# A change to a kernel

A Trainium2 kernel in Tile. Each change is traced through the code before it is run; then its result is given, and at the end why.

## The inputs

From the reference program:

~~~python
D_MODEL = 1024
BATCH = 1
SEQ = 512
DEPTH = 1
DEC_BATCH = 8
DEC_SEQ = 1
PAST_LEN = 4096
PAGE_SIZE = 128
D_CONV_A = D_MODEL
K_A = 3
EXPAND = 2
D_INNER = EXPAND * D_MODEL
HEAD_DIM = 64
N_HEADS = D_INNER // HEAD_DIM
N_GROUPS = 4
HEADS_PER_GROUP = N_HEADS // N_GROUPS
D_STATE = 128
K_B = 4
CHUNK = 128
D_XBC = D_INNER + 2 * N_GROUPS * D_STATE
D_FF = 4 * D_MODEL
EPS = 1e-6
_SECTION_WIDTHS = [D_CONV_A, D_CONV_A, D_CONV_A, D_INNER, D_XBC, N_HEADS, D_MODEL, D_MODEL]
SPLIT_POINTS = [int(v) for v in np.cumsum(_SECTION_WIDTHS)[:-1]]
D_IN_PROJ = int(sum(_SECTION_WIDTHS))
kernel_name = 'hybrid_shortconv_ssd_decoder_step'
_drawn_inputs = setup_inputs
def setup_inputs(seed: int = 0) -> dict:
    key = jax.random.key(seed)
    ks = jax.random.split(key, 32)
    f32 = jnp.float32
    def nrm(k, shape, scale):
        return jax.random.normal(k, shape, f32) * scale
    Ld = DEPTH
    dt0 = jnp.exp(jax.random.uniform(ks[10], (Ld, N_HEADS), f32, math.log(1e-3), math.log(1e-1)))
    return {
        'x_prompt': nrm(ks[0], (BATCH, SEQ, D_MODEL), 1.0),
        'x_sample': nrm(ks[1], (DEC_BATCH, DEC_SEQ, D_MODEL), 1.0),
        'c_prompt': nrm(ks[2], (BATCH, D_MODEL), 1.0),
        'c_sample': nrm(ks[3], (DEC_BATCH, D_MODEL), 1.0),
        'state_shortconv': nrm(ks[4], (Ld, DEC_BATCH, K_A - 1, D_CONV_A), 1.0),
        'state_ssm_conv': nrm(ks[5], (Ld, DEC_BATCH, K_B - 1, D_XBC), 1.0),
        'state_ssm': nrm(ks[6], (Ld, DEC_BATCH, N_HEADS, HEAD_DIM, D_STATE), 0.5),
        'w_ada': nrm(ks[7], (Ld, D_MODEL, 6 * D_MODEL), 0.5 * D_MODEL ** -0.5),
        'b_ada': nrm(ks[8], (Ld, 6 * D_MODEL), 0.02),
        'norm1_g': 1.0 + nrm(ks[9], (Ld, D_MODEL), 0.05),
        'w_in': nrm(ks[11], (Ld, D_MODEL, D_IN_PROJ), D_MODEL ** -0.5),
        'conv_a_w': nrm(ks[12], (Ld, K_A, D_CONV_A), K_A ** -0.5),
        'w_a_out': nrm(ks[13], (Ld, D_CONV_A, D_MODEL), D_CONV_A ** -0.5),
        'conv_b_w': nrm(ks[14], (Ld, K_B, D_XBC), K_B ** -0.5),
        'conv_b_b': nrm(ks[15], (Ld, D_XBC), 0.02),
        'dt_bias': dt0 + jnp.log(-jnp.expm1(-dt0)),
        'a_log': jnp.log(jax.random.uniform(ks[16], (Ld, N_HEADS), f32, 1.0, 16.0)),
        'd_skip': 1.0 + nrm(ks[17], (Ld, N_HEADS), 0.1),
        'ssm_norm_g': 1.0 + nrm(ks[18], (Ld, D_INNER), 0.05),
        'w_b_out': nrm(ks[19], (Ld, D_INNER, D_MODEL), D_INNER ** -0.5),
        'w_o': nrm(ks[20], (Ld, D_MODEL, D_MODEL), D_MODEL ** -0.5),
        'norm2_g': 1.0 + nrm(ks[21], (Ld, D_MODEL), 0.05),
        'w_mlp1': nrm(ks[22], (Ld, D_MODEL, D_FF), D_MODEL ** -0.5),
        'w_mlp2': nrm(ks[23], (Ld, D_FF, D_MODEL), D_FF ** -0.5),
        'norm_f_g': 1.0 + nrm(ks[24], (D_MODEL,), 0.05),
    }
def setup_inputs(seed=0):
    import zlib
    import numpy as np
    out = dict(_drawn_inputs(seed))
    spreads = {}
    factors = {'d_skip': 7.04, 'ssm_norm_g': 6.596, 'norm2_g': 3.544}
    for name, (base, spread) in spreads.items():
        noise = np.random.default_rng([zlib.crc32(name.encode()), seed]).standard_normal(out[name].shape)
        drawn = base * np.exp(spread * noise) if base else spread * noise
        out[name] = __import__('jax').numpy.asarray(drawn.astype(out[name].dtype))
    for name, factor in factors.items():
        out[name] = (out[name] * factor).astype(out[name].dtype)
    return out
~~~

## The kernel

This version passes the check below. Parts that the changes do not touch are left out, as marked.

~~~python
from contextlib import ExitStack
import concourse.bass as bass
import concourse.tile as tile
from concourse import mybir
from concourse._compat import with_exitstack
from concourse.masks import make_identity, make_upper_triangular
F32 = mybir.dt.float32
F32R = mybir.dt.float32r
BF16 = mybir.dt.bfloat16
AF = mybir.ActivationFunctionType
ALU = mybir.AluOpType
AX = mybir.AxisListType
PSUM = bass.MemoryType.PSUM
DRAM = bass.MemoryType.DRAM
P = 128
D = 1024
KT = D // P
NP = 512
NS = 8
T = NP + NS
TH = T // 2
PART = ((256, 520), (0, 256))
PART_C = ((2, 3, 4), (0, 1))
NC = NP // P
# ... lines 25 to 27 left out
SLOT = 530
NSLOT = 63
EPS = 1e-6
PLAN = {'silu': [5, 10],
# ... lines 32 to 34 left out
 'state': [15, 21],
# ... lines 36 to 38 left out
 'split': [3, 3],
 'evac': 0,
 'order': {'scan3': 2, 'scan2': 5, 'scan1': 5, 'scan_w': -2, 'scan_m': 5},
# ... lines 42 to 52 left out
 'scale': [22, 37, 45, 55],
# ... lines 54 to 60 left out
 'last': [0, 2]}
# ... lines 62 to 64 left out
def tile_hybrid_step(
    ctx: ExitStack,
    tc: tile.TileContext,
    x_prompt, x_sample, c_prompt, c_sample, state_shortconv, state_ssm_conv, state_ssm,
    w_ada, b_ada, norm1_g, w_in, conv_a_w, w_a_out, conv_b_w, conv_b_b, dt_bias, a_log,
    d_skip, ssm_norm_g, w_b_out, w_o, norm2_g, w_mlp1, w_mlp2, norm_f_g,
    y_prompt, y_sample, nsc_prompt, nbc_prompt, nss_prompt, nsc_sample, nbc_sample, nss_sample,
):
    nc = tc.nc
    x_prompt, x_sample = x_prompt[0], x_sample.rearrange("b l d -> (b l) d")
    w_ada, w_in, w_a_out, w_b_out = w_ada[0], w_in[0], w_a_out[0], w_b_out[0]
    w_o, w_mlp1, w_mlp2 = w_o[0], w_mlp1[0], w_mlp2[0]
    V, S, G, PE, SY = nc.vector, nc.scalar, nc.gpsimd, nc.tensor, nc.sync
    cp = ctx.enter_context(tc.tile_pool(name="cp", bufs=1))
    wp = ctx.enter_context(tc.tile_pool(name="wp", bufs=3))
    ap = ctx.enter_context(tc.tile_pool(name="ap", bufs=NSLOT))
    sp = ctx.enter_context(tc.tile_pool(name="sp", bufs=4))
    pp = ctx.enter_context(tc.tile_pool(name="pp", bufs=2, space=PSUM))
    dp = ctx.enter_context(tc.tile_pool(name="dp", bufs=1, space=DRAM))
    ctx.enter_context(tc.manual_schedule(engines={
        mybir.EngineType.PE, mybir.EngineType.Activation, mybir.EngineType.DVE, mybir.EngineType.SP,
        mybir.EngineType.Pool}))
    uid = [0]
    def nm(s):
        uid[0] += 1
        return f"{s}_{uid[0]}"
    def const(shape, name, dtype=F32):
        return cp.tile(shape, dtype, name=name, tag=name)
    def act(name, dtype=F32):
        return ap.tile([P, SLOT], dtype, name=nm(name), tag="act", bufs=NSLOT)
    def pre(name):
        return ap.tile([P, SLOT], F32, name=nm(name), tag="pre", bufs=3)
    def small(shape, name):
        return sp.tile(shape, F32, name=nm(name), tag="small", bufs=4)
    def aux(name):
        return pp.tile([P, 512], F32, name=nm(name), tag="aux", bufs=4)
    def mmtile(name):
        return pp.tile([P, 2, 512], F32, name=nm(name), tag="mm", bufs=2)
    def halves(ap_):
        return ap_.rearrange("p (h c) -> p h c", h=2)
    def chunks(ap_):
        return ap_.rearrange("p (c q) -> p c q", c=NC)
    def tt(out, in0, in1, op):
        V.tensor_tensor(out=out, in0=in0, in1=in1, op=op)
    def stt(out, in0, scalar, in1, op0=ALU.mult, op1=ALU.add):
        V.scalar_tensor_tensor(out=out, in0=in0, scalar=scalar, in1=in1, op0=op0, op1=op1)
    def ts_(out, in0, s1, s2=None, op0=ALU.mult, op1=ALU.add):
        if s2 is None:
            V.tensor_scalar(out=out, in0=in0, scalar1=s1, scalar2=None, op0=op0)
        else:
            V.tensor_scalar(out=out, in0=in0, scalar1=s1, scalar2=s2, op0=op0, op1=op1)
    def a_copy(out, in_, func=AF.Copy, **kw):
        S.activation(out=out, in_=in_, func=func, **kw)
    def mm(out, lhsT, rhs, start=True, stop=True):
        PE.matmul(out, lhsT=lhsT, rhs=rhs, start=start, stop=stop)
    xa = {}
    def load_xa(c, h):
        xa[c, h] = t = act("xa")
        src = x_prompt[c * P:(c + 1) * P] if c < NC else x_sample
        SY.dma_start(out=t[0:P if c < NC else NS, 0:512], in_=src[:, h * 512:(h + 1) * 512])
    for c in range(2):
        load_xa(c, 0)
    cl = wp.tile([P, KT, 256], F32, name="cl", tag="w", bufs=3).rearrange("p k n -> p (k n)")
    SY.dma_start(out=cl[0:1, 0:D], in_=c_prompt)
    SY.dma_start(out=cl[1:9, 0:D], in_=c_sample)
    for c, h in ((2, 0), (3, 0), (4, 0), (4, 1), (0, 1), (1, 1), (2, 1), (3, 1)):
        load_xa(c, h)
    ident = const([P, P], "ident")
    make_identity(nc, ident)
    cT = const([P, KT, 32], "cT")
    ssq = const([P, 5, 2], "ssq")
    G.memset(cT, 0.0)
    G.memset(ssq, 1.0)
    pw0, pw1, pw2 = act("pw"), act("pw"), act("pw")
    p1, p2, sta, stb = pw0[:, 0:P], pw0[:, P:2 * P], pw2[:, 0:P], pw2[:, P:2 * P]
    r0 = 0
    P1 = {}
    for keys, src, n in ((("b_ada",), b_ada[0].rearrange("(n p) -> n p", p=P), 48),
                         (("n1",), norm1_g[0].rearrange("(n p) -> n p", p=P), 8),
                         (("cbb",), conv_b_b[0].rearrange("(n p) -> n p", p=P), 24),
# ... lines 145 to 147 left out
        G.dma_start(out=p1[r0:r0 + n * len(keys), :], in_=src)
        for key in keys:
            P1[key] = r0
            r0 += n
    G.dma_start(out=p2[0:96, :], in_=conv_b_w[0].rearrange("k (n p) -> (k n) p", p=P))
    ones = const([P, P], "ones")
    G.memset(ones, 1.0)
    tri = const([P, P], "tri")
    make_upper_triangular(nc, tri, val=1.0, diag=True)
    wdt = act("wdt")[:, 0:256].rearrange("p (k n) -> p k n", n=32)
    G.dma_start(out=wdt, in_=w_in[:, C_DT:C_DT + 32].rearrange("(k p) n -> p k n", p=P))
    bc_rows = state_ssm_conv[0].rearrange("b k (t p) -> (b k t) p", p=P)
    G.dma_start(out=pw1[:, 0:384].rearrange("r (g p) -> r g p", p=P),
                in_=bc_rows[0:384].rearrange("(g r) p -> r g p", r=P))
    G.dma_start(out=pw1[0:120, 384:512], in_=bc_rows[384:504])
    G.dma_start(out=stb[0:72, :], in_=bc_rows[504:576])
    G.dma_start(out=sta, in_=state_shortconv[0].rearrange("b k (t p) -> (b k t) p", p=P))
    bias_h = const([P, 32], "bias_h")
    G.dma_start(out=bias_h, in_=dt_bias.partition_broadcast(P).rearrange("q o h -> q (o h)"))
    alog_h = const([P, 32], "alog_h")
    G.dma_start(out=alog_h, in_=a_log.partition_broadcast(P).rearrange("q o h -> q (o h)"))
    dsk_h = const([P, 32], "dsk_h")
    G.dma_start(out=dsk_h, in_=d_skip.partition_broadcast(P).rearrange("q o h -> q (o h)"))
    dtt = const([P, 5, 32], "dtt")
    G.memset(dtt, 0.0)
    wd = [act("wd", F32R)[:, 0:512].rearrange("p (k n) -> p k n", n=P) for _ in range(2)]
    for i in range(2):
# ... lines 175 to 198 stand in the diff
            ps2 = aux("padt")
            PE.transpose(ps2[:, 0:P], ms, ident)
            view = ps2[:, 0:P].rearrange("p (j r) -> p j r", j=4)
            for i, prm in enumerate(prms):
                m = const([P, 2, 9], f"mod_{prm}_{blk}")
                tt(m, view[:, 2 * i:2 * i + 2, 0:9],
                   par("b_ada", 8 * prm + 2 * blk, 2).unsqueeze(2).to_broadcast([P, 2, 9]), ALU.add)
                if gkey and prm in (1, 4):
                    stt(m, m, 1.0, par(gkey, 2 * blk, 2).unsqueeze(2).to_broadcast([P, 2, 9]), ALU.add, ALU.mult)
                mod[prm, blk] = m
        return rest
    def mp(prm, k):
        return mod[prm, k // 2][:, k % 2, 0:1]
    def msm(prm, k):
        return mod[prm, k // 2][:, k % 2, 1:9]
    wins, tiles, splits, rests = [], {}, {}, []
    hooks, mid, end = {}, 1, 3
    mats = {"in": w_in, "a": w_a_out, "b": w_b_out, "o": w_o, "m1": w_mlp1, "m2": w_mlp2}
    def win(mat, r0, c0, i, xs, evac=None, first=True, last=True, n1=TH):
        wins.append(((mat, r0, c0), i, xs, evac, first, last, n1))
    def load_w(key):
        if key not in tiles:
            mat, r0, c0 = key
            t = wp.tile([P, KT, 256], F32, name=nm("wt"), tag="w", bufs=3)
            SY.dma_start(out=t, in_=mats[mat][r0:r0 + D, c0:c0 + 256].rearrange("(k p) n -> p k n", p=P))
            tiles[key] = t
    def split_w(n):
        key, i = wins[n][0:2]
        src = tiles[key][:, :, i * P:(i + 1) * P]
        hi = wp.tile([P, KT, P], F32R, name=nm("wh"), tag="wh", bufs=3)
        lo = wp.tile([P, KT, P], F32R, name=nm("wl"), tag="wl", bufs=3)
# ... lines 230 to 236 stand in the diff
    def product_part(ps, n, ks, h):
        hi, lo = splits[n]
        xs, first, last = wins[n][2](), *wins[n][4:6]
        c0, c1 = PART[h]
        for k in ks:
            xh, xl = xs[k]
            for i, (w_, x_) in enumerate(((hi, xh), (hi, xl), (lo, xh))):
                mm(ps[:, 0, 0:c1 - c0], w_[:, k, :], x_[:, c0:c1], first and k == 0 and i == 0,
                   last and k == KT - 1 and i == 2)
    def product(ps, n, ks):
        hi, lo = splits[n]
        xs, first, last, n1 = wins[n][2](), *wins[n][4:7]
        for k in ks:
            xh, xl = xs[k]
            for i, (w_, x_) in enumerate(((hi, xh), (hi, xl), (lo, xh))):
                for h in range(2):
# ... lines 253 to 258 stand in the diff
        a_copy(hi[:, 0:n], v[:, 0:n])
        tt(lo[:, 0:n], v[:, 0:n], hi.bitcast(F32)[:, 0:n], ALU.subtract)
        return hi, lo
# ... lines 262 to 269 stand in the diff
    bexp = const([P, NS, NPAIR], "bexp")
    cexp = const([P, NS, NPAIR], "cexp")
    szs = const([P, NPAIR, NS], "szs")
    mst = const([P, 10, KT], "mst")
    xbc, szt = {}, {}
    ct, btok, cbm = {}, {}, {}
    ys = [None] * NPAIR
    def xbc_evac(ps, w, t):
# ... lines 278 to 286 stand in the diff
        xbc[t] = cv
        def finish():
            stt(cv[:, NP:T], raw[:, NP:T], par2[:, 72 + t:73 + t], pb[:, t, :])
            a_copy(cv[:, 0:T], cv[:, 0:T], AF.Silu)
            if t < 16:
                V.tensor_copy(out=xs_all[:, :, t], in_=cv[:, NP:T])
            else:
                g, dst = t % 4, bexp if t < 20 else cexp
                V.tensor_copy(out=dst[:, :, 4 * g:4 * g + 4], in_=cv[:, NP:T].unsqueeze(2).to_broadcast([P, NS, 4]))
        if t < 16:
            e = t % 2
            for key, f, args in (("silu", finish, ()), ("tok", scan1, (t,)), ("state", scan2, (t,)), ("out", scan3, (t,))):
                at(PLAN[key][e], w - e, f, *args)
        else:
            at(PLAN["bc_silu"][w > 4], w, finish)
            if t >= 20:
                at(PLAN["bc"][w > 4], w, bc_group, t - 20)
    def bc_group(g):
        bt, ct_ = xbc.pop(16 + g), xbc.pop(20 + g)
        pt, pcb = aux("pbt"), aux("pcb")
        for c in range(NC):
            cs = slice(c * P, (c + 1) * P)
            PE.transpose(pt[:, cs], bt[:, cs], ident)
            mm(pcb[:, cs], bt[:, cs], ct_[:, cs])
# ... lines 311 to 314 left out
    def scan_w(j):
        st = scan[j] = {}
        pab = [aux("pab") for _ in range(2)]
        for h in range(2):
            mm(pab[h], selb[:, 2 * j + h:2 * j + h + 1].to_broadcast([96, P]), at3)
        e2 = st["e2"] = act("e2")
        segs = st["seg"] = [act("seg") for _ in range(2)]
        for h in range(2):
            hd, rows, sv = 2 * j + h, slice(64 * h, 64 * h + 64), chunks(segs[h][:, 0:NP])
            tt(sv, chunks(pab[h]), acs[:, :, hd:hd + 1].to_broadcast([P, NC, P]), ALU.subtract)
            G.affine_select(out=sv, in_=sv, pattern=[[0, NC], [1, P]], compare_op=ALU.is_ge, fill=-1e30,
# ... lines 326 to 332 left out
    def scan1(j):
        hv, xT_, st = slice(2 * j, 2 * j + 2), xbc[j], scan[j]
        ptx = aux("ptx")
        for c in range(NC):
            PE.transpose(ptx[:, c * P:(c + 1) * P], xT_[:, c * P:(c + 1) * P], ident)
        pv = ptx.rearrange("p (c h e) -> p c h e", c=NC, h=2)
        for key, f in (("xdec", dd), ("xdt", dtt)):
            st[key] = act(key)
            tt(st[key][:, 0:NP].rearrange("p (c h e) -> p c h e", c=NC, h=2), pv,
               f[:, 0:NC, hv].unsqueeze(3).to_broadcast([P, NC, 2, 64]), ALU.mult)
    def scan2(j):
        g, st = j // 4, scan[j]
        pst = aux("pst")
        for c in range(NC):
            cs = slice(c * P, (c + 1) * P)
            mm(pst[:, cs], btok[g][:, cs], st["xdec"][:, cs])
# ... lines 349 to 354 left out
    def scan3(j):
        g, st, xT_, sz = j // 4, scan.pop(j), xbc.pop(j), szt.pop(j)
        hc, e2 = st["hc"], st["e2"]
        pyd, pyo = aux("pyd"), aux("pyo")
        for c in range(NC):
            cs = slice(c * P, (c + 1) * P)
            for h in range(2):
                mm(pyd[64 * h:64 * h + 64, cs], st["xdt"][:, c * P + 64 * h:c * P + 64 * h + 64], st["seg"][h][:, cs])
        for c in range(1, NC):
            cs = slice(c * P, (c + 1) * P)
            mm(pyo[:, cs], hc[:, (c - 1) * P:c * P], ct[g][:, cs])
        PE.transpose(pyo[:, 0:P], hc[:, 3 * P:4 * P], ident)
# ... lines 367 to 369 left out
        hf = sp.tile([P, P], F32, name=nm("hf"), tag="hf", bufs=2)
        a_copy(hf, pyo[:, 0:P])
        tt(y[:, P:NP], y[:, P:NP], e2[:, 0:384], ALU.add)
        tt(y[:, 0:NP], y[:, 0:NP], sz[:, 0:NP], ALU.mult)
        ys[j] = y
        at(end, cur[0] + 1, lambda: SY.dma_start(
            out=nss_prompt[0, 0, 2 * j:2 * j + 2].rearrange("h p n -> (h p) n"), in_=hf))
    def z_evac(ps, w, j):
        t = act("sz")
        a_copy(halves(t[:, 0:T]), ps[:, :, 0:TH], AF.Silu)
        V.tensor_copy(out=szs[:, j, :], in_=t[:, NP:T])
        szt[j] = t
    cg, acv, ya, yah = {}, {}, {}, []
    def ac_evac(ps, w, k):
        cg[k] = act("cg")
        a_copy(halves(cg[k][:, 0:T]), ps[:, :, 0:TH])
    def ah_evac(ps, w, k):
        m, cv = act("m"), act("acv")
        tt(halves(m[:, 0:T]), ps[:, :, 0:TH], halves(cg.pop(k)[:, 0:T]), ALU.mult)
        acv[k] = cv
        def finish():
            a_copy(cv[:, 0:NP], m[:, 0:NP], AF.Copy, scale=par("ca2", k))
            for kk in (1, 0):
                stt(cv[:, 2 - kk:NP], m[:, 0:NP - 2 + kk], par(f"ca{kk}", k), cv[:, 2 - kk:NP])
            stt(cv[:, NP:T], m[:, NP:T], par("ca2", k), pa[:, k, :])
            V.tensor_copy(out=mst[:, :, k], in_=m[:, NP - 2:T])
        at(end, w + 1, finish)
    def ab_evac(ps, w, k):
        t = ya[k] = acv.pop(k)
        tt(halves(t[:, 0:T]), ps[:, :, 0:TH], halves(t[:, 0:T]), ALU.mult)
# ... lines 400 to 402 left out
    def sample_prep():
# ... lines 404 to 407 left out
        pq = aux("pq")
        for i, t in enumerate((xs_all, bexp, cexp)):
            PE.transpose(pq[:, i * P:(i + 1) * P], t.rearrange("p b j -> p (b j)"), ident)
        for h in range(2):
            ts_(smp["x"][:, h * 64:(h + 1) * 64], pq[:, h * 64:(h + 1) * 64], sdt[:, 0, h:h + 1])
        V.tensor_copy(out=smp["b"], in_=pq[:, P:2 * P])
        V.tensor_copy(out=smp["c"], in_=pq[:, 2 * P:3 * P])
    def sample_load(q):
        smp[q] = pre("hn")
        SY.dma_start(out=smp[q][:, 0:512], in_=st_in[:, q * 512:(q + 1) * 512])
# ... lines 418 to 424 left out
        V.tensor_reduce(out=smp["y"][:, 4 * q:4 * q + 4], in_=v3(t1), op=ALU.add, axis=AX.X)
# ... lines 426 to 435 left out
        V.tensor_reduce(out=ysq, in_=yq.rearrange("p b (g j) -> p g b j", g=4), op=ALU.add, axis=AX.X)
# ... lines 437 to 442 left out
        V.tensor_copy(out=stg[:, 0:88].rearrange("p (r t) -> p r t", t=8), in_=rst[:, :, t0:t0 + 8])
# ... lines 444 to 470 left out
        V.reciprocal(out=r, in_=r)
# ... lines 472 to 498 left out
        V.tensor_copy(out=out[:, NP:T], in_=prs[:, 0:NS])
    def add_square(acc, t, first, n=T):
# ... lines 501 to 530 left out
        SY.dma_start(out=gate[k][:, 0:T], in_=gscr[k])
# ... lines 532 to 546 left out
        V.tensor_copy(out=x_[:, NP:T], in_=t)
# ... lines 548 to 550 left out
        SY.dma_start(out=xrs[k][:, 0:T], in_=xscr[k])
    def wo_evac(ps, w, k):
        x_ = act("x2")
# ... lines 554 to 558 left out
        V.tensor_copy(out=v[:, T:T + 9], in_=mod[3, k // 2][:, k % 2, :])
# ... lines 560 to 571 left out
    def make_u2(k):
        us, v, hi = small([P, NS], "us"), act("v2"), act("hi", F32R)
        rb, x_ = sq2[1], x2[k]
# ... lines 575 to 582 left out
    def make_u2_lo(k):
        v, hi = u3[k]
        lo = act("lo", F32R)
        stt(lo[:, 0:NP], v[:, 0:NP], mp(3, k), hi.bitcast(F32)[:, 0:NP], ALU.add, ALU.subtract)
        G.tensor_tensor(out=lo[:, NP:T], in0=v[:, NP:T], in1=hi.bitcast(F32)[:, NP:T], op=ALU.subtract)
# ... lines 588 to 596 left out
        V.tensor_copy(out=sh, in_=ps[:, 1, TH:TH + 9])
# ... lines 598 to 601 left out
    def m1_square(r):
        hi, lo = act("hi", F32R), act("lo", F32R)
# ... lines 604 to 628 left out
    def last_evac(ps, h):
        o, (c0, c1) = KT - 1, PART[h]
        x_ = x2[o]
# ... lines 632 to 654 left out
    def finish_tile(o, cs=range(5)):
# ... lines 656 to 659 left out
        pt, pts = aux("pt"), aux("pts")
        for c in cs:
            if c < NC:
                PE.transpose(pt[:, c * P:(c + 1) * P], x2[o][:, c * P:(c + 1) * P], ident)
            else:
                PE.transpose(pts[0:NS, 0:P], x2[o][:, NP:T], ident)
        for c in cs:
            n = P if c < NC else NS
            src = pt[:, c * P:(c + 1) * P] if c < NC else pts[0:NS, 0:P]
            tt(yo[c][h][0:n, i * P:(i + 1) * P], src, gbc[h][0:n, i * P:(i + 1) * P], ALU.mult)
    u = []
    U = lambda: u
    def in_pair(c0, evac, *keys):
        for i in range(2):
            win("in", 0, c0, i, U, lambda ps, w, i=i: evac(ps, w, keys[i]))
# ... lines 675 to 677 left out
    for i in range(8):
        if i % 4 == 0:
            bc_pairs(i // 2)
        for e in range(2):
            at(PLAN["decay"][e], len(wins), scan_w, 2 * i + e)
            at(PLAN["mask"][e], len(wins), scan_m, 2 * i + e)
        in_pair(C_X + 256 * i, xbc_evac, 2 * i, 2 * i + 1)
        in_pair(C_Z + 256 * i, z_evac, 2 * i, 2 * i + 1)
    W_A = len(wins)
    for q in range(4):
        for c0, evac in ((C_C, ac_evac), (C_H, ah_evac), (C_B, ab_evac)):
            in_pair(c0 + 256 * q, evac, 2 * q, 2 * q + 1)
    W_GA = len(wins)
    for q in range(4):
        in_pair(C_GA + 256 * q, g_evac, 2 * q, 2 * q + 1)
    W_GB = len(wins)
    for q in range(4):
        in_pair(C_GB + 256 * q, g_evac, 8 + 2 * q, 9 + 2 * q)
    W_AO = len(wins)
    for k in range(KT):
        win("a", 0, 256 * (k // 2), k % 2, lambda: yah, lambda ps, w, k=k: ao_evac(ps, w, k))
    W_BO = len(wins)
    for k in range(KT):
        for a in range(2):
            win("b", D * a, 256 * (k // 2), k % 2, lambda a=a: yn[8 * a:8 * a + 8],
                (lambda ps, w, k=k: bo_evac(ps, w, k)) if a else None, a == 0, a == 1)
    W_WO = len(wins)
    for k in range(KT):
        win("o", 0, 256 * (k // 2), k % 2, lambda: mg, lambda ps, w, k=k: wo_evac(ps, w, k))
    W_M = len(wins)
    W_U3 = W_M + PLAN["u3"]
    for hf_ in range(2):
        for q in range(16):
            late = len(wins) >= W_U3
            win("m1", 0, 2048 * hf_ + 256 * (q // 2), q % 2, lambda v=u3 if late else u2: v, m1_evac,
                n1=TH if late else SLOT - TH)
        for k in range(KT):
            for a in range(2):
                win("m2", 2048 * hf_ + D * a, 256 * (k // 2), k % 2, lambda a=a, h=hf_: hm[16 * h + 8 * a:16 * h + 8 * a + 8],
                    (lambda ps, w, k=k, h=hf_: m2_evac(ps, w, k, h)) if a else None, a == 0, a == 1)
    NW = len(wins)
    def split_ya(k):
        yah.append(split(ya.pop(k)))
    ada_w = {}
    def ada_load(prms, k):
        ada_w[prms, k] = []
        for prm in prms:
            for i in range(2):
                t = act("wa")
                SY.dma_start(out=t[:, 0:512], in_=w_ada[k * P:(k + 1) * P, D * prm + 512 * i:D * prm + 512 * i + 512])
                ada_w[prms, k].append(t)
    def ada_step(prms, k):
        if k == 0:
            ada_w[prms] = aux("pada")
        ps = ada_w[prms]
        for j, t in enumerate(ada_w.pop((prms, k))):
            mm(ps[32 * j:32 * j + 32, :], cT[:, k, :], t[:, 0:512], k == 0, k == KT - 1)
        if k == KT - 1:
            ms = act("ms")
            a_copy(ms[:, 0:512], ps)
            at(mid, cur[0] + 1, ada_finish, prms, ms)
    def ada_finish(prms, ms):
        ps = aux("padt")
        for s4 in range(4):
            PE.transpose(ps[:, s4 * P:(s4 + 1) * P], ms[:, s4 * P:(s4 + 1) * P], ident)
        view = ps.rearrange("p (s j r) -> p j s r", s=4, j=4)
        for i, prm in enumerate(prms):
            m = const([P, KT, 9], f"mod_{prm}")
            tt(m.rearrange("p (j s) r -> p j s r", s=4), view[:, 2 * i:2 * i + 2, :, 0:9],
               par("b_ada", 8 * prm, 8).rearrange("p (j s) -> p j s", s=4).unsqueeze(3).to_broadcast([P, 2, 4, 9]),
               ALU.add)
            if prm == 4:
                stt(m, m, 1.0, par("n2", 0, 8).unsqueeze(2).to_broadcast([P, KT, 9]), ALU.add, ALU.mult)
            for b in range(4):
                mod[prm, b] = m[:, 2 * b:2 * b + 2, :]
    for d, prms in zip(PLAN["ada"], ((2, 4), (3, 5))):
        for k in range(KT):
            at(d + 4 * k - PLAN["ada_load"], W_A, ada_load, prms, k)
            at(d + 4 * k, W_A, ada_step, prms, k)
    at(PLAN["prep"], W_A, sample_prep)
    for q in range(32):
        at(PLAN["slice"] + 4 * q - PLAN["slice_load"], W_A, sample_load, q)
        at(PLAN["slice"] + 4 * q, W_A, sample_slice, q)
    at(PLAN["slice"] + 4 * 31 + 2, W_A, sample_out)
    for i in range(3):
        at(PLAN["rows"] + 8 * i, W_GA, conv_states, 8 * i)
    at(PLAN["rows_a"], W_GA, conv_states_a)
    for k in range(KT):
        at(PLAN["ya"] + 4 * k, W_GB, split_ya, k)
        at(end, W_AO + k - 2, load_gate, k)
        at(end, W_BO + 2 * k - 1, load_gate, 8 + k)
    for g in range(4):
        for i in range(2):
            at(PLAN["square"] + 8 * g + 4 * i, W_GA, norm_a, g, i)
            at(PLAN["scale"][g] + 4 * i, W_GB, norm_c, g, i)
        at(PLAN["spread"][g], W_GB, norm_b, g)
    at(PLAN["rstd"], W_GB, norm_r)
    for k in range(KT):
        at(end, W_WO - 2 + k, load_x, k)
    at(2, W_M, norm2_r)
    at(0, W_M + 1, norm2_b)
    for k in range(KT):
        at(PLAN["make_u2"] + 4 * k, W_M, make_u2, k)
        at(PLAN["make_u2"] + 4 * k + PLAN["lo_u2"], W_M, make_u2_lo, k)
    at(end, W_M + 4, load_g)
    cur = [0]
    firsts = {}
# ... lines 785 to 791 stand in the diff
            state["load"] += 1
    def splits_to(n, whole=True):
        while state["split"] < NW and state["split"] <= n:
            split_w(state["split"])
            state["split"] += 1
# ... lines 797 to 809 stand in the diff
        n = P if c < NC else NS
        a_copy(junk[0:n, 0:512], xa[c, h][0:n, 0:512], AF.Square, accum_out=ssq[0:n, c, h:h + 1])
    a_copy(dmy, ident[:, 0:1], AF.Silu)
    for c in range(2):
        x_square(c, 0)
    a_copy(cl[0:9, 0:D], cl[0:9, 0:D], AF.Silu)
    a_copy(dmy, ident[:, 0:1], AF.Sqrt)
    for c, h in ((2, 0), (3, 0), (4, 0), (4, 1), (0, 1), (1, 1), (2, 1), (3, 1)):
        x_square(c, h)
    xT = []
    def x_tile(k):
        px = aux("px")
        for c in range(NC):
            PE.transpose(px[:, c * P:(c + 1) * P], xa[c, k // 4][:, (k % 4) * P:(k % 4 + 1) * P], ident)
        xT.append(act("xT"))
        V.tensor_copy(out=xT[k][:, 0:NP], in_=px)
    par1 = const([P, P], "par1")
    par2 = const([P, 96], "par2")
    xss = const([P, KT, NS], "xss")
    for k in range(4):
        x_tile(k)
    pc = aux("pc")
    for k in range(KT):
        PE.transpose(pc[:, k * 32:k * 32 + 9], cl[0:9, k * P:(k + 1) * P], ident[0:9, 0:9])
    V.tensor_copy(out=cT[:, :, 0:9], in_=pc[:, 0:256].rearrange("p (k r) -> p k r", r=32)[:, :, 0:9])
    pxs = aux("pxs")
    for k in range(KT):
        PE.transpose(pxs[:, k * NS:(k + 1) * NS], xa[4, k // 4][0:NS, (k % 4) * P:(k % 4 + 1) * P],
                     ident[0:NS, 0:NS])
    V.tensor_copy(out=xss, in_=pxs[:, 0:KT * NS].rearrange("p (k n) -> p k n", n=NS))
    for k in range(4, 6):
        x_tile(k)
    def par(key, i, n=1):
        return par1[:, P1[key] + i:P1[key] + i + n]
    ssum = const([P, 5], "ssum")
    tt(ssum, ssq[:, :, 0], ssq[:, :, 1], ALU.add)
    rst1 = const([P, 5], "rst1")
    ts_(ssum, ssum, 1.0 / D, EPS)
    rstd_small(ssum, 5, rst1)
    for k in range(6, KT):
        x_tile(k)
    prb, prs = aux("prb"), aux("prs")
    for c in range(NC):
        mm(prb[:, c * P:(c + 1) * P], rst1[:, c:c + 1].to_broadcast([P, P]), ident)
    mm(prs[:, 0:NS], rst1[0:NS, 4:5].to_broadcast([NS, P]), ident[0:NS, 0:NS])
    rb1 = act("rb1")
    xns = const([P, KT, NS], "xns")
    V.tensor_copy(out=rb1[:, 0:NP], in_=prb)
    tt(xns, xss, prs[:, 0:NS].unsqueeze(1).to_broadcast([P, KT, NS]), ALU.mult)
    for k in range(KT):
        V.tensor_copy(out=xT[k][:, NP:T], in_=xss[:, k, :])
    sel = const([96, 32], "sel")
    selb = const([96, 32], "selb", BF16)
    for q in range(3):
        V.tensor_copy(out=sel[32 * q:32 * q + 32, :], in_=ident[32 * q:32 * q + 32, 32 * q:32 * q + 32])
    V.tensor_copy(out=selb, in_=sel)
    ppar = aux("ppar")
    PE.transpose(ppar[:, 0:P], p1, ident)
    PE.transpose(ppar[:, P:P + 96], p2[0:96, :], ident[0:96, 0:96])
    V.tensor_copy(out=par1, in_=ppar[:, 0:P])
    V.tensor_copy(out=par2, in_=ppar[:, P:P + 96])
    def make_u(b):
        us = small([P, 2, NS], "us")
        tt(us, xns[:, 2 * b:2 * b + 2, :], mod[1, b][:, :, 1:9], ALU.mult)
        tt(us, us, mod[0, b][:, :, 1:9], ALU.add)
        vs = []
        for i in range(2):
            k = 2 * b + i
            v, hi = act("v"), act("hi", F32R)
            stt(v[:, 0:NP], xT[k][:, 0:NP], mp(1, k), rb1[:, 0:NP], ALU.mult, ALU.mult)
            a_copy(hi[:, 0:NP], v[:, 0:NP], AF.Identity, bias=mp(0, k))
            a_copy(hi[:, NP:T], us[:, i, :])
            vs.append((v, hi))
        for i in range(2):
            v, hi = vs[i]
            lo = act("lo", F32R)
            stt(lo[:, 0:NP], v[:, 0:NP], mp(0, 2 * b + i), hi.bitcast(F32)[:, 0:NP], ALU.add, ALU.subtract)
            tt(lo[:, NP:T], us[:, i, :], hi.bitcast(F32)[:, NP:T], ALU.subtract)
            u.append((hi, lo))
    pb = const([P, NXB, NS], "pb")
    pa = const([P, KT, NS], "pa")
    def cached_rows():
        ps, ps1 = aux("pcs"), aux("pcs")
        for g in range(4):
            n = P if g < 3 else 120
            PE.transpose(ps[:, g * P:g * P + n], pw1[0:n, g * P:(g + 1) * P], ident[0:n, 0:n])
        PE.transpose(ps1[:, 0:72], stb[0:72, :], ident[0:72, 0:72])
        PE.transpose(ps1[:, P:2 * P], sta, ident)
        v7 = ps[:, 0:504].rearrange("p (b k t) -> p b k t", k=3, t=NXB)
        v1 = ps1[:, 0:72].rearrange("p (b k t) -> p b k t", b=1, k=3)
        va = ps1[:, P:2 * P].rearrange("p (b k t) -> p b k t", k=2, t=KT)
        pbv, pav = pb.rearrange("p t b -> p b t"), pa.rearrange("p t b -> p b t")
        tmp = act("pbt")[:, 0:NXB * NS].rearrange("p (b t) -> p b t", t=NXB)
        for k in range(3):
            w_ = par2[:, 24 * k:24 * k + 24].unsqueeze(1)
            dst = tmp if k else pbv
            tt(dst[:, 0:7, :], v7[:, :, k, :], w_.to_broadcast([P, 7, NXB]), ALU.mult)
            tt(dst[:, 7:8, :], v1[:, :, k, :], w_, ALU.mult)
            if k:
                tt(pbv, pbv, tmp, ALU.add)
        tt(pbv, pbv, par("cbb", 0, 24).unsqueeze(1).to_broadcast([P, NS, NXB]), ALU.add)
        tmp = tmp[:, :, 0:KT]
        for k in range(2):
# ... lines 913 to 957 stand in the diff
    NH = 160
    dtf = dtt.rearrange("p c h -> p (c h)")
    da = const([P, 5, 32], "da")
    acs = const([P, NC, 32], "acs")
    dd = const([P, NC, 32], "dd")
    cd = const([P, NC, 32], "cd")
    at3 = const([96, 512], "at3", BF16)
    sdt = const([P, 2, 2], "sdt")
    dsb = act("dsb")
    def dt_a():
        for h in range(2):
            a_copy(dsb[0:64, h * TH:(h + 1) * TH], pdt[h][0:64, 0:TH])
    def dt_b():
        pdd = aux("pdd")
        for c in range(5):
            n = P if c < NC else NS
            mm(pdd[0:n, c * 32:(c + 1) * 32], dsb[0:64, c * P:c * P + n], sel[0:64, :])
        tt(dtt[:, 0:NC, :], pdd[:, 0:P].rearrange("p (c h) -> p c h", h=32),
           bias_h.unsqueeze(1).to_broadcast([P, NC, 32]), ALU.add)
        tt(dtt[0:NS, NC, :], pdd[0:NS, P:NH], bias_h[0:NS, :], ALU.add)
# ... lines 978 to 982 left out
        a_copy(e_, e_, AF.Exp, scale=-1.0)
        a_copy(na, alog_h, AF.Exp)
        ts_(s_, e_, 1.0, 2.0)
        V.reciprocal(out=s_, in_=s_)
        ts_(na, na, -1.0)
        gt = G.tensor_tensor
        gt(out=s_, in0=s_, in1=e_, op=ALU.mult)
        gt(out=q_, in0=s_, in1=s_, op=ALU.mult)
        G.tensor_scalar(out=e_, in0=q_, scalar1=2.0 / 17, scalar2=2.0 / 15, op0=ALU.mult, op1=ALU.add)
        for d in (13, 11, 9, 7, 5, 3, 1):
            gt(out=e_, in0=e_, in1=q_, op=ALU.mult)
            G.tensor_scalar(out=e_, in0=e_, scalar1=2.0 / d, scalar2=None, op0=ALU.add)
        gt(out=e_, in0=e_, in1=s_, op=ALU.mult)
    def dt_b2():
        na, e_ = smp.pop("na"), smp.pop("e")
        stt(dtf, dtf, 0.0, e_, ALU.max, ALU.add)
        tt(da, dtt, na.unsqueeze(1).to_broadcast([P, 5, 32]), ALU.mult)
        da3 = act("da3")[:, 0:384].rearrange("p (c r h) -> p c r h", r=3, h=32)
        V.tensor_copy(out=da3, in_=da[:, 0:NC, :].unsqueeze(2).to_broadcast([P, NC, 3, 32]))
        smp["da3"] = da3
        dscr = dp.tile([2, NS, 32], F32, name="dscr", tag="dscr")
        SY.dma_start(out=dscr[0], in_=dtt[0:NS, NC, :])
        SY.dma_start(out=dscr[1], in_=da[0:NS, NC, :])
        for i in range(2):
            SY.dma_start(out=sdt[:, i, :], in_=dscr[i].rearrange("b (j h) -> (b j) h", h=2))
    def dt_c():
        pac, pat3 = aux("pac"), aux("pat3")
        da_ = da[:, 0:NC, :].rearrange("p c h -> p (c h)")
        mm(pac[:, 0:P], tri, da_)
        mm(pac[:, P:2 * P], ones, da_)
        da3 = smp.pop("da3")
        for c in range(NC):
            mm(pat3[0:96, c * P:(c + 1) * P], da3[:, c].rearrange("p r h -> p (r h)"), tri)
        acf, ddf = acs.rearrange("p c h -> p (c h)"), dd.rearrange("p c h -> p (c h)")
        a_copy(acf, pac[:, 0:P])
        tt(ddf, pac[:, P:2 * P], acf, ALU.subtract)
        a_copy(ddf, ddf, AF.Exp)
        tt(ddf, ddf, dtf[:, 0:P], ALU.mult)
        a_copy(cd.rearrange("p c h -> p (c h)"), pac[:, P:2 * P], AF.Exp)
        a0, a1 = (act("a3")[0:96, 0:512] for _ in range(2))
        b0, b1 = (ap.tile([96, 512], BF16, name=nm("b3"), tag="act", bufs=NSLOT) for _ in range(2))
        a_copy(b0, pat3[0:96, :])
        tt(a0, pat3[0:96, :], b0, ALU.subtract)
        a_copy(b1, a0)
        tt(a1, a0, b1, ALU.subtract)
        V.tensor_copy(out=at3[0:32, :], in_=b0[0:32, :])
        V.tensor_copy(out=at3[32:64, :], in_=b1[32:64, :])
# ... lines 1030 to 1041 stand in the diff
        for q in range(4):
            if q == (1 if n == W_M + 1 else PLAN["evac" if early else "evac2"]) and wins[n - 1][3]:
                wins[n - 1][3](ps_of.pop(n - 1), n - 1)
            if q in PLAN["split" if early else "split2"]:
                splits_to(n + 2, q == PLAN["split" if early else "split2"][1])
# ... lines 1047 to 1054 stand in the diff
    for h in range(2):
        ps = mmtile("ps")
        for q in range(4):
            n = NW - 2 + q // 2
            product_part(ps, n, range(4 * (q % 2), 4 * (q % 2) + 4), h)
            run(NW - 2 + h, q)
            if h and q == PLAN["last"][0]:
                finish_tile(KT - 1, PART_C[0])
                last_rstd(0)
            if h and q == PLAN["last"][1]:
                last_out(0)
        last_evac(ps, h)
# ... lines 1067 to 1069 left out
_INS = ['x_prompt', 'x_sample', 'c_prompt', 'c_sample', 'state_shortconv', 'state_ssm_conv', 'state_ssm',
        'w_ada', 'b_ada', 'norm1_g', 'w_in', 'conv_a_w', 'w_a_out', 'conv_b_w', 'conv_b_b', 'dt_bias', 'a_log',
# ... lines 1072 to 1075 left out
def kernel(**inputs):
# ... lines 1077 to 1082 left out
    arrays, args = {}, []
    for name in _INS:
        a = _np.ascontiguousarray(inputs[name])
        arrays[f"in_{name}_dram"] = a
        args.append(nc.dram_tensor(f"in_{name}_dram", a.shape, _mybir.dt.from_np(a.dtype), kind="ExternalInput").ap())
    for i, (shape, dtype) in enumerate(_OUTS):
        dt = _mybir.dt.from_np(_np.dtype(dtype))
        args.append(nc.dram_tensor(f"out_{i}_dram", shape, dt, kind="ExternalOutput").ap())
    with _tile.TileContext(nc) as tc:
        tile_hybrid_step(tc, *args)
    r = _run(nc, [arrays], core_ids=[0])
    return tuple(r.results[0][f"out_{i}_dram"] for i in range(len(_OUTS)))
~~~

## The check

Each version is built for the chip and then run in the instruction-level simulator with its race detector on. The run must end, and the outputs must be finite and agree with the reference within bounds. A version can fail by a data race, a semaphore race, a deadlock, NaN or inf, wrong values, a read of memory that it has not written, or a refusal by the build. The simulator fills memory that was never written with NaN and refuses most reads of bytes that still belong to an earlier tile. Tile gives a tile its slot at its first write; tiles of one tag take their slots in the order in which the code first writes them, while other ready work may be reordered; a deadlock over slots is found when the kernel is built.

## Change 1, to the kernel above

~~~diff
--- before.py
+++ after.py
@@ -175,24 +175,20 @@
         G.memset(wd[i].bitcast(F32), 0.0)
     mod = {}
     def load_ada(prms, blk):
-        out = []
-        for prm in prms:
-            c0 = D * prm + 256 * blk
-            for i in range(2):
-                half = []
-                for kh in range(2):
-                    t = act("wa")
-                    v = t[:, 0:512].rearrange("p (k n) -> p k n", n=P)
-                    SY.dma_start(out=v, in_=w_ada[512 * kh:512 * kh + 512, c0 + i * P:c0 + (i + 1) * P]
-                                 .rearrange("(k p) n -> p k n", p=P))
-                    half.append(v)
-                out.append(half)
+        out = {}
+        for kq in range(4):
+            for prm in prms:
+                c0 = D * prm + 256 * blk
+                v = out[prm, kq] = act("wa")[:, 0:512].rearrange("p (k n) -> p k n", n=256)
+                SY.dma_start(out=v, in_=w_ada[256 * kq:256 * kq + 256, c0:c0 + 256]
+                             .rearrange("(k p) n -> p k n", p=P))
         return out
     def ada_block(wt, prms, blk, gkey=None):
         ps = aux("pada")
         for k in range(KT):
             for j in range(4):
-                mm(ps[32 * j:32 * j + 32, 0:P], cT[:, k, :], wt[j][k // 4][:, k % 4, :], k == 0, k == KT - 1)
+                w_ = wt[prms[j // 2], k // 2][:, k % 2, (j % 2) * P:(j % 2 + 1) * P]
+                mm(ps[32 * j:32 * j + 32, 0:P], cT[:, k, :], w_, k == 0, k == KT - 1)
         ms = sp.tile([P, P], F32, name=nm("ms"), tag="ms", bufs=2)
         a_copy(ms, ps[:, 0:P])
         def rest():
@@ -230,7 +226,7 @@
         a_copy(hi, src)
         splits[n] = (hi, lo)
         def rest():
-            (G if n < 3 else V).tensor_tensor(out=lo, in0=src, in1=hi.bitcast(F32), op=ALU.subtract)
+            tt(lo, src, hi.bitcast(F32), ALU.subtract)
         rests.append(rest)
     def half(ps, h):
         return ps[h] if isinstance(ps, list) else ps[:, h, :]
@@ -253,6 +249,33 @@
                     nh = n1 if h else TH
                     mm(half(ps, h)[:, 0:nh], w_[:, k, :], x_[:, h * TH:h * TH + nh],
                        first and k == 0 and i == 0, last and k == KT - 1 and i == 2)
+    parts, spilled = {}, {}
+    def load_half(pair, kh):
+        key = wins[2 * pair][0]
+        mat, r0, c0 = key
+        if key not in tiles:
+            tiles[key] = wp.tile([P, KT, 256], F32, name=nm("wt"), tag="w", bufs=3)
+        SY.dma_start(out=tiles[key][:, 4 * kh:4 * kh + 4, :],
+                     in_=mats[mat][r0 + 512 * kh:r0 + 512 * kh + 512, c0:c0 + 256].rearrange("(k p) n -> p k n", p=P))
+    def split_half(n, kh):
+        key, i = wins[n][0:2]
+        src = tiles[key][:, 4 * kh:4 * kh + 4, i * P:(i + 1) * P]
+        hi, lo = (act(x, F32R)[:, 0:512].rearrange("p (k n) -> p k n", n=P) for x in ("hh", "hl"))
+        a_copy(hi, src)
+        tt(lo, src, hi.bitcast(F32), ALU.subtract)
+        parts[n, kh] = hi, lo
+    def product_half(ps, n, ks, first, last):
+        xs = wins[n][2]()
+        for k in ks:
+            hi, lo = parts[n, k // 4]
+            xh, xl = xs[k]
+            for i, (w_, x_) in enumerate(((hi, xh), (hi, xl), (lo, xh))):
+                for h in range(2):
+                    mm(half(ps, h)[:, 0:TH], w_[:, k % 4, :], x_[:, h * TH:(h + 1) * TH],
+                       k == first and i == 0, k == last and i == 2)
+    def spill(ps, n):
+        spilled[n] = act("spl")
+        a_copy(halves(spilled[n][:, 0:T]), ps[:, :, 0:TH])
     def split(v, n=T):
         hi = act("hi", F32R)
         lo = act("lo", F32R)
@@ -262,8 +285,8 @@
     def at(q, w, fn, *args):
         hooks.setdefault(4 * w + q, []).append((fn, args))
     def run(w, q):
-        while 4 * w + q in hooks:
-            for fn, args in sorted(hooks.pop(4 * w + q), key=lambda h: PLAN["order"].get(h[0].__name__, 0)):
+        while hooks and min(hooks) <= 4 * w + q:
+            for fn, args in sorted(hooks.pop(min(hooks)), key=lambda h: PLAN["order"].get(h[0].__name__, 0)):
                 fn(*args)
     rst = const([P, 11, NXB], "rst")
     xs_all = const([P, NS, NPAIR], "xs_all")
@@ -278,9 +301,15 @@
         raw, cv = act("raw"), act("cv")
         views = ([(halves(raw[:, 0:T]), halves(cv[:, 0:T]), ps[:, :, 0:TH])] if not isinstance(ps, list) else
                  [(raw[:, h * TH:(h + 1) * TH], cv[:, h * TH:(h + 1) * TH], ps[h][:, 0:TH]) for h in range(2)])
-        for r_, c_, p_ in views:
-            a_copy(r_, p_)
-            a_copy(c_, p_, AF.Identity, scale=par2[:, 72 + t:73 + t], bias=par("cbb", t))
+        sp_ = spilled.pop(w, None)
+        for h, (r_, c_, p_) in enumerate(views):
+            if sp_ is None:
+                a_copy(r_, p_)
+                a_copy(c_, p_, AF.Identity, scale=par2[:, 72 + t:73 + t], bias=par("cbb", t))
+            else:
+                tt(r_, p_, sp_[:, h * TH:(h + 1) * TH], ALU.add)
+        if sp_ is not None:
+            a_copy(cv[:, 0:T], raw[:, 0:T], AF.Identity, scale=par2[:, 72 + t:73 + t], bias=par("cbb", t))
         for k in (2, 1, 0):
             stt(cv[:, 3 - k:NP], raw[:, 0:NP - 3 + k], par2[:, 24 * k + t:24 * k + t + 1], cv[:, 3 - k:NP])
         V.tensor_copy(out=rst[:, :, t], in_=raw[:, NP - 3:T])
@@ -785,7 +814,7 @@
     for n, wn in enumerate(wins):
         firsts.setdefault(wn[0], n)
     load_order = sorted(firsts, key=lambda k: firsts[k])
-    state = {"load": 0, "split": 0}
+    state = {"load": 3, "split": 6}
     def loads_to(n):
         while state["load"] < len(load_order) and firsts[load_order[state["load"]]] <= n:
             load_w(load_order[state["load"]])
@@ -797,13 +826,16 @@
         while whole and rests:
             rests.pop(0)()
     A1 = (0, 1)
-    loads_to(0)
+    load_half(0, 0)
     ada_w[A1, 0] = load_ada(A1, 0)
     ada_w[A1, 1] = load_ada(A1, 1)
-    loads_to(2)
-    for b in (2, 3):
-        ada_w[A1, b] = load_ada(A1, b)
-    loads_to(4)
+    load_half(1, 0)
+    load_half(2, 0)
+    ada_w[A1, 2] = load_ada(A1, 2)
+    load_half(0, 1)
+    ada_w[A1, 3] = load_ada(A1, 3)
+    load_half(1, 1)
+    load_half(2, 1)
     dmy = const([P, 1], "dmy")
     junk = pre("junk")
     def x_square(c, h):
@@ -913,45 +945,69 @@
             tt(tmp if k else pav, va[:, :, k, :], par(f"ca{k}", 0, 8).unsqueeze(1).to_broadcast([P, NS, KT]), ALU.mult)
         tt(pav, pav, tmp, ALU.add)
     xscr = dp.tile([KT, P, T], F32, name="xscr", tag="xscr")
-    start_ps = [mmtile("ps"), mmtile("ps"), [aux("ps") for _ in range(2)]]
-    def start_product(n, b):
-        product(start_ps[n], n, (2 * b, 2 * b + 1))
-    def start_u(b, n):
-        splits_to(n)
-        ada_block(ada_w.pop((A1, b)), A1, b, "n1")()
-        make_u(b)
     def keep_warm(n):
         pw = aux("pw")
         for _ in range(n):
             mm(pw[:, 0:P], ident, ident)
-    start_u(0, 1)
+    def ada_now(b):
+        return ada_block(ada_w.pop((A1, b)), A1, b, "n1")
+    ps_of = {}
+    for n in range(2):
+        split_half(n, 0)
+    ada_now(0)()
+    make_u(0)
     keep_warm(8)
     for n in range(2):
-        start_product(n, 0)
-    start_u(1, 2)
-    start_product(2, 0)
+        ps_of[n] = mmtile("ps")
+        product_half(ps_of[n], n, (0, 1), 0, 3)
+    cached_rows()
+    ada_now(1)()
+    make_u(1)
+    for n in (2, 3):
+        split_half(n, 0)
     for n in range(2):
-        start_product(n, 1)
-    start_u(2, 2)
-    start_product(2, 1)
-    start_u(3, 2)
-    cached_rows()
-    for n in range(3):
-        start_product(n, 2)
-    for n in range(3):
-        start_product(n, 3)
-    for k in range(KT):
+        product_half(ps_of[n], n, (2, 3), 0, 3)
+        spill(ps_of.pop(n), n)
+    for n in (4, 5):
+        split_half(n, 0)
+    ps_of[2] = mmtile("ps")
+    product_half(ps_of[2], 2, range(4), 0, 3)
+    spill(ps_of.pop(2), 2)
+    rest2 = ada_now(2)
+    ps_of[3] = mmtile("ps")
+    product_half(ps_of[3], 3, (0, 1), 0, 3)
+    rest2()
+    make_u(2)
+    product_half(ps_of[3], 3, (2, 3), 0, 3)
+    spill(ps_of.pop(3), 3)
+    ps_of[4] = mmtile("ps")
+    product_half(ps_of[4], 4, range(4), 0, 7)
+    rest3 = ada_now(3)
+    ps_of[5] = mmtile("ps")
+    product_half(ps_of[5], 5, (0, 1), 0, 7)
+    rest3()
+    make_u(3)
+    for n in range(2):
+        split_half(n, 1)
+    product_half(ps_of[5], 5, (2, 3), 0, 7)
+    loads_to(6)
+    for k in range(4):
         SY.dma_start(out=xscr[k], in_=xT[k][:, 0:T])
-    for i in range(2):
-        src = wdt[:, 4 * i:4 * i + 4, :]
-        a_copy(wd[i][:, :, 0:32], src)
-        tt(wd[i][:, :, 32:64], src, wd[i].bitcast(F32)[:, :, 0:32], ALU.subtract)
-    pdt = [aux("pdt") for _ in range(2)]
-    for k in range(KT):
+    loads_to(8)
+    for k in range(4, KT):
+        SY.dma_start(out=xscr[k], in_=xT[k][:, 0:T])
+    pdt = []
+    def dt_product():
         for i in range(2):
-            for h in range(2):
-                mm(pdt[h][:, 0:TH], wd[k // 4][:, k % 4, :], u[k][i][:, h * TH:(h + 1) * TH],
-                   k == 0 and i == 0, k == KT - 1 and i == 1)
+            src = wdt[:, 4 * i:4 * i + 4, :]
+            a_copy(wd[i][:, :, 0:32], src)
+            tt(wd[i][:, :, 32:64], src, wd[i].bitcast(F32)[:, :, 0:32], ALU.subtract)
+        pdt.extend(aux("pdt") for _ in range(2))
+        for k in range(KT):
+            for i in range(2):
+                for h in range(2):
+                    mm(pdt[h][:, 0:TH], wd[k // 4][:, k % 4, :], u[k][i][:, h * TH:(h + 1) * TH],
+                       k == 0 and i == 0, k == KT - 1 and i == 1)
     dcol = const([P, NPAIR], "dcol")
     V.tensor_copy(out=dcol[0:64, :], in_=dsk_h[0:64, 0:32:2])
     V.tensor_copy(out=dcol[64:P, :], in_=dsk_h[64:P, 1:32:2])
@@ -1030,12 +1086,33 @@
         V.tensor_copy(out=at3[64:96, :], in_=a1[64:96, :])
     for q, f in zip(PLAN["dt"], (dt_b, dt_b2, dt_c)):
         at(q, 3, f)
-    ps_of = dict(enumerate(start_ps))
     for n in range(2):
+        ps_of[n] = [aux("ps") for _ in range(2)]
+        product_half(ps_of[n], n, (4, 5), 4, 7)
+    for n in range(2):
+        product_half(ps_of[n], n, (6, 7), 4, 7)
+        split_half(2 + n, 1)
+        cur[0] = n
         wins[n][3](ps_of.pop(n), n)
-        splits_to(3 + n)
+    dt_product()
     dt_a()
-    for n in range(3, NW - 2):
+    for n in range(2, 6):
+        cur[0] = n
+        if n == 2:
+            ps_of[n] = [aux("ps") for _ in range(2)]
+        first = 4 if n < 4 else 0
+        for q in (2, 3):
+            if q == 2 and n < 4:
+                split_half(n + 2, 1)
+            if q == 2 and n >= 4:
+                splits_to(n + 2)
+            if n == 3 and q == 2:
+                ps_of[n] = [aux("ps") for _ in range(2)]
+            product_half(ps_of[n], n, (2 * q, 2 * q + 1), first, 7)
+            if q == 2 and n > 2:
+                wins[n - 1][3](ps_of.pop(n - 1), n - 1)
+            run(n, q)
+    for n in range(6, NW - 2):
         cur[0] = n
         loads_to(n + 6)
         early = n < 40
@@ -1047,8 +1124,7 @@
             if q == 0:
                 ps_of[n] = mmtile("ps") if wins[n][4] else ps_of.pop(n - 1)
             product(ps_of[n], n, (2 * q, 2 * q + 1))
-            for w in ([2, 3] if n == 3 and q == mid else [1, 2, 3] if n == 3 and q == end else [n]):
-                run(w, q)
+            run(n, q)
     cur[0] = NW - 2
     splits_to(NW - 1)
     wins[NW - 3][3](ps_of.pop(NW - 3), NW - 3)
~~~

### Trace

1. The hunks, in the diff's order.
- `load_ada`: per block 8 `act` tiles, viewed [P, 2, 256] and keyed `(prm, kq)`. `ada_block` reads them by `prms[j // 2]`, `k // 2`, `k % 2`, `(j % 2) * P`.
- `split_w`: the low part is always on Vector.
- New `load_half`, `split_half`, `product_half`, `spill`: tag `w` (3 slots), `act` (63), PSUM `mm` (2) and `aux` (4).
- `run`: executes every hook with a key at or below the present one.
- `xbc_evac`: adds a spilled partial sum.
- `state` starts at load 3, split 6.
- Load order on SP: `load_half(2, 0)` now stands before the loads of ada blocks 2 and 3.
- Start-up products: windows 0 to 3 spill the first half of K; windows 4 and 5 stay in `mm`. `dt_product` is delayed.
- Main loop: windows 0 to 5 are finished apart, and the loop starts at 6.

2. Ada indices. For j=3, k=5 the weight is `wt[prms[1], 2][:, 1, 128:256]`. That tile holds rows 512 to 767, and k%2=1 gives 640 to 767, which is k-tile 5. Columns are c0+128 to c0+255. The old `wt[3][1][:, 1, :]` held rows 640 to 767 and the same columns. The last trip, k=7, reads `kq`=3, second half, rows 896 to 1023. The indices close.

3. Half products. For n=0, k=0..3 use `parts[0, 0]`, start at k=0 and stop at k=3; then k=4..7 use `parts[0, 1]` in two `aux` tiles, start at k=4. For n=4, k=0..3 go into `ps_of[4]` and k=4..7 add to it, because `first` is 0 and `k == first` is never true there. `split_half(n + 2, 1)` at n=2 and 3 supplies `parts[4, 1]` and `parts[5, 1]`. Each half of each `ps` is its own 2 KiB bank (TH=260 fp32, 1040 bytes), so no start flag clears another group's bits. The Trainium skill's page on PSUM gives that clearing as one bank by the written quadrants.

4. Spill and evacuation. `spill` writes columns 0 to 519, and `tt(r_, p_, sp_[:, h * TH:(h + 1) * TH], ALU.add)` reads 0 to 259, then 260 to 519. It has one PSUM input and one in SBUF, within the limit of one PSUM tensor input. Windows 0 to 3 pass a list, so `views` has two entries. Windows 4 and 5 find no spill and take the old path. Values close.

5. PSUM slots late in the start. `ps_of[4]` and `ps_of[5]` hold both `mm` slots; windows 0 and 1 hold all four `aux` slots. Between them stand only `product_half`, `split_half` and the evacuations, none of which asks for `aux`. `pdt` follows both evacuations. `ps_of[2]` and `ps_of[3]` can each coexist with the two slots freed by `dt_a` or the previous evacuation. Window 6 takes an `mm` slot that window 4 has left. No cycle.

6. Hooks. Window 4 is evacuated at n=5, q=2, and its `silu` key is 16+5=21, one below the present 22. The new `min(hooks) <= 4 * w + q` picks it up. Key order is kept inside a drain. The unprinted values of `PLAN` cannot be checked further.

7. Live `act` tiles in the start. xa 10, pw 3, wdt 1, wd 2 and ada 32 make 48; the xT tiles come as xa tiles go. After rb1 there are about 46, and after the first four half splits 50. Each ada block then returns 8. The count stays under 63, so capacity alone is no fault.

8. Tag `w` at `loads_to(8)`. Window 8's tile (pair 4) needs the slot of pair 1, whose last reader is `split_half(3, 1)`, later in the code but on ACT and Vector. SP waits there. The stores behind it are xT[4..7], which Activation and Vector do not need before that split, and pairs 1's halves were issued earlier. It closes.

9. Tag `w` at `load_half(2, 0)`. Do three slots suffice? First writes are `cl`, pair 0, pair 1, pair 2: the fourth needs a freed slot. Pairs 0 and 1 are read by half splits far below, and their second halves are loaded behind this DMA on SP. Only `cl` can go first. Its last reader is `PE.transpose(pc[:, k * 32:k * 32 + 9], cl[0:9, ...])`. SP is in `manual_schedule`, so `ada_w[A1, 2] = load_ada(A1, 2)` and block 3 stand behind the blocked DMA.

10. What must happen before `pc`? On PE, `x_tile(0)` to `x_tile(3)` come first. Each takes one `aux` tile, which fills all four. `pc` is the fifth, so it needs `px` of k=0 released by `V.tensor_copy(out=xT[k][:, 0:NP], in_=px)`. That copy is the first write of `xT[0]`, an `act` tile.

11. Can `xT[0]` get its slot? Tiles of one tag are first written in code order. The 16 `wa` tiles of blocks 2 and 3 have tag `act` and are written in the code before `xT[0]`. Their writes are behind `load_half(2, 0)` on SP. Free `act` slots do not help, since the order is the obstacle. The cycle is: pair 2's load waits for the release of `cl`; `cl` waits for `pc`; `pc` waits for an `aux` slot; that waits for the copy into `xT[0]`; that waits for the first writes of ada blocks 2 and 3; those wait on SP for pair 2's load.

12. The old order against the same cycle: SP issued pair 0, blocks 0 and 1, pair 1, blocks 2 and 3, and only then `loads_to(4)`, pair 2. Every `wa` tile had been first written before SP stopped for `cl`, so `xT[0]` was free to follow and `pc` could run. The link that closes the cycle is new, made by moving `load_half(2, 0)` above `load_ada(A1, 2)`.

13. Weighing. Indices, accumulation groups, spill arithmetic, PSUM slots and the later weight load all close. The cycle over slots of steps 9 to 11 depends on no timing and is met while the kernel is built, before any value is computed. Outside the printed lines it rests on the stated first-write order within a tag. The forecast is a deadlock over slots in the start-up section.

Verdict before the run: it deadlocks (chance of passing: 22 in 100).

### Result

The version deadlocked.

~~~text
DeadlockException: Deadlock detected!
Tile pc_61_271 (needed by I-272, InstMatmult from kernel.py::865) is waiting for a slot of tag 'aux' of pool 'pp' (bufs=4); all of that tag's slots are held by px_53_243, px_55_250, px_57_257, px_59_264.
Tile wt_35_188 (needed by I-189, InstDMACopy from kernel.py::258) is waiting for a slot of tag 'w' of pool 'wp' (bufs=3); all of that tag's slots are held by cl_78, wt_17_152, wt_34_186.
If the tiles on a line above must be live at the same time, raise bufs= for their tag or give some of them another tag.
  line 1167, in kernel: with _tile.TileContext(nc) as tc:
~~~

## Trying a fix

Steps 9 to 11 found this cycle: `wt_35_188` is pair 2's tile, kept out by `cl_78`; `pc_61_271` needs `aux` slots held by four `px` tiles. All ada tiles must be loaded before the blocked DMA, so only `load_half(2, 0)` moves.

~~~diff
--- before.py
+++ after.py
@@ -831,8 +831,8 @@
     ada_w[A1, 1] = load_ada(A1, 1)
     load_half(1, 0)
-    load_half(2, 0)
     ada_w[A1, 2] = load_ada(A1, 2)
     load_half(0, 1)
     ada_w[A1, 3] = load_ada(A1, 3)
+    load_half(2, 0)
     load_half(1, 1)
     load_half(2, 1)
~~~

All 32 `wa` tiles are now first written before SP waits for `cl`; 48 `act` slots are taken, and even eight `xT` tiles and `rb1` make only 57 of 63. The copies into `xT` free `aux`, `pc` runs and `cl` goes. Pair 1's second half waits behind pair 2, but `pc` needs neither. The remaining risk is a fault the deadlock hid, in the late hooks or the windows up to 5, which rest partly on left-out `PLAN` values. Chance of passing: 73 in 100.

The patched version passed the check.

The run confirms that the moved line cures the fault and that nothing hidden behind it fails the check; the patched version was not run on a chip. It gives up the place of pair 2's first half ahead of ada blocks 2 and 3. Pair 1's second half stands behind that load, and so behind the wait for `cl`, in both orders. "must be loaded before the blocked DMA" holds only while `cl` keeps tag `w`; another tag for it would also break this cycle.

## Why change 1 failed

The deciding rule is the stated one that tiles of one tag are first written in code order. It supplies the link that the message does not name: the copy into `xT[0]` cannot precede the `wa` loads queued on SP, although `act` slots are free.

The earlier kernel also kept `cl` in tag `w`. Its `loads_to(4)` stood after blocks 2 and 3, so SP stopped only when every `wa` load had been issued.

On a chip. The build stops while the instructions are being ordered, so no program exists and nothing reaches a chip.

The trace in hindsight. The forecast before the first run was right. Step 11 decided it, on the counts of steps 9 and 10; its link through `xT[0]` rests on the stated first-write rule.

Step 7 is false in "after the first four half splits 50". By the printed lines, two `split_half` calls, making four tiles, bring the count to 50; after the fourth call it is 44: blocks 0 and 1 have returned 16 tiles and `pw1` and `pw2` two more, against eight tiles kept in `u` and four new split tiles. Its conclusion, under 63, holds on the printed lines.

Step 6 rests on the left-out lines of `bc_pairs` for which tile window 4 carries, and says that the unprinted values of `PLAN` cannot be checked. The patched version's pass settles, for the simulator, the doubts over half products, spills and hooks.

To carry over. When a change moves a load earlier on a manually scheduled DMA queue, count its tag's slots at that point. If it must wait for a release, check whether that release needs anything queued behind the same load, either directly or through a tile whose tag has earlier first writes there.
